# A change to a kernel

A Trainium2 kernel in Tile. Each change is traced through the code before it is run; then its result is given, and at the end why.

## The inputs

From the reference program:

~~~python
D_MODEL = 2048
BATCH = 1
SEQ = 512
DEPTH = 1
CTX_LEN = 256
GRID_W = 64
HEAD_DIM = 128
ATT_W = (3 * D_MODEL) // 4
N_Q_HEADS = ATT_W // HEAD_DIM
N_KV_HEADS = 4
Q_PER_KV = N_Q_HEADS // N_KV_HEADS
KV_W = N_KV_HEADS * HEAD_DIM
FNET_W = D_MODEL // 4
N_FNET_GROUPS = 4
FNET_GROUP = FNET_W // N_FNET_GROUPS
ROPE_THETA = 10000.0
ROPE_AXIS_DIM = HEAD_DIM // 2
ROPE_NFREQ = ROPE_AXIS_DIM // 2
Q_BLOCK = 128
EPS = 1e-6
OFF_Q = 0
OFF_K = OFF_Q + ATT_W
OFF_V = OFF_K + KV_W
OFF_ZA = OFF_V + KV_W
OFF_UB = OFF_ZA + ATT_W
OFF_ZB = OFF_UB + FNET_W
OFF_GA = OFF_ZB + FNET_W
OFF_GB = OFF_GA + D_MODEL
IN_W = OFF_GB + D_MODEL
R_ZA = 0
R_UB = OFF_UB - OFF_ZA
R_ZB = OFF_ZB - OFF_ZA
R_GA = OFF_GA - OFF_ZA
R_GB = OFF_GB - OFF_ZA
kernel_name = "hybrid_gqa_fnet_gated_dit_block"
_drawn_inputs = setup_inputs
def setup_inputs(seed: int = 0) -> dict:
    key = jax.random.key(seed)
    ks = jax.random.split(key, 16)
    f32 = jnp.float32
    nrm = lambda k, shape, s: jax.random.normal(k, shape, f32) * s
    return {
        "x": nrm(ks[0], (BATCH, SEQ, D_MODEL), 1.0),
        "c": nrm(ks[1], (BATCH, D_MODEL), 1.0),
        "ctx": nrm(ks[2], (BATCH, CTX_LEN, D_MODEL), 1.0),
        "c_ctx": nrm(ks[3], (D_MODEL,), 1.0),
        "w_ada": nrm(ks[4], (DEPTH, D_MODEL, 3 * D_MODEL), D_MODEL ** -0.5),
        "b_ada": nrm(ks[5], (DEPTH, 3 * D_MODEL), 0.01),
        "norm_g": 1.0 + nrm(ks[6], (DEPTH, D_MODEL), 0.01),
        "w_in": nrm(ks[7], (DEPTH, D_MODEL, IN_W), D_MODEL ** -0.5),
        "q_norm_g": 1.0 + nrm(ks[8], (DEPTH, HEAD_DIM), 0.01),
        "k_norm_g": 1.0 + nrm(ks[9], (DEPTH, HEAD_DIM), 0.01),
        "w_proj_a": nrm(ks[10], (DEPTH, ATT_W, D_MODEL), ATT_W ** -0.5),
        "w_proj_b": nrm(ks[11], (DEPTH, FNET_W, D_MODEL), FNET_W ** -0.5),
        "w_out": nrm(ks[12], (DEPTH, D_MODEL, D_MODEL), D_MODEL ** -0.5),
        "final_g": 1.0 + nrm(ks[13], (D_MODEL,), 0.01),
    }
def setup_inputs(seed=0):
    import zlib
    import numpy as np
    out = dict(_drawn_inputs(seed))
    spreads = {}
    factors = {'ctx': 5.043,
     'b_ada': 8.0,
     'norm_g': 8.0,
     'q_norm_g': 8.0,
     'k_norm_g': 8.0,
     'final_g': 5.567}
    for name, (base, spread) in spreads.items():
        noise = np.random.default_rng([zlib.crc32(name.encode()), seed]).standard_normal(out[name].shape)
        drawn = base * np.exp(spread * noise) if base else spread * noise
        out[name] = __import__('jax').numpy.asarray(drawn.astype(out[name].dtype))
    for name, factor in factors.items():
        out[name] = (out[name] * factor).astype(out[name].dtype)
    return out
~~~

## The kernel

This version passes the check below. Parts that the changes do not touch are left out, as marked.

~~~python
from contextlib import ExitStack
import numpy as np
import concourse.bass as bass
import concourse.tile as tile
from concourse import mybir
from concourse._compat import with_exitstack
from concourse.masks import make_identity
F32 = mybir.dt.float32
F32R = mybir.dt.float32r
ACT = mybir.ActivationFunctionType
ALU = mybir.AluOpType
AX = mybir.AxisListType
PSUM = bass.MemoryType.PSUM
DRAM = bass.MemoryType.DRAM
P = 128
D = 2048
T = 512
C = 256
KK = D // P
HD = 128
NH = 12
NKV = 4
GQ = NH // NKV
NKEY = T + C
KT = NKEY // P
EPS = 1e-6
GRID = 64
THETA = 10000.0
O_Q, O_K, O_V, O_ZA, O_UB, O_ZB, O_GA, O_GB, IN_W = 0, 1536, 2048, 2560, 4096, 4608, 5120, 7168, 9216
START = [O_UB + P * i for i in range(4)] + [O_ZB + P * i for i in range(4)] + [O_Q, O_Q + P]
NS = len(START)
GROUPS = [(0, 1), (1, 1), (2, 2), (4, 4), (8, 4), (12, 4)]
RAW = 4
HL = (3, 1)
FORMS = ("Z5", "S2", "S3", "S4")
CHAIN = ((0, 0), (0, 1), (1, 1), (1, 0))
PRODUCTS = (("P1", "A11", 0, "a"), ("Q5", "Z5", 1, "b"), ("P2", "A12", ((1, 0),), "a"), ("Q6", "S2", 2, "b"),
            ("P7", "S3", ((0, 1), (1, 1)), "c"), ("Q3", "S4", ((1, 1),), "b"), ("Q4", "A22", 3, "c"))
ONE_GROUP = ("P1", "Q5", "P2", "Q6", "P7", "Q3", "Q4")
BY_DVE_GATES, BY_DVE_OUT = (1,), ()
CHUNKS = (0, 2, 1, 3)
BRANCH_A, BRANCH_B = (0, 1, 2, 3, 4, 5), (6, 7)
def between(g, name, pc):
    f = {"P1": "Z5", "P2": "S2", "Q6": "S3", "P7": "S4"}.get(name)
    return [("form", f, pc - 1)] if f and g == 0 and pc in (1, 2) else []
XCH = [(0, 4), (4, 4), (8, 4), (12, 2), (14, 2)]
def start_pieces():
    off, r = 0, []
    for kb, nk in GROUPS:
        per = 8 // nk
        new = [(kb, nk, t, min(per, NS - t)) for t in range(0, NS, per)]
        new += [(kb + i, min(2, nk), -1, 4) for i in range(0, nk, 2)]
        for p in new:
            cols = p[1] * p[3] * P
            r.append((off, cols) + p)
            off += cols * P
    return r
@with_exitstack
def block_kernel(ctx, tc, xT, ctxT, x, c_row, w_ss, w_gate, vecs, qkg, rope, dft_c, dft_s,
                 w_start, w_kv, w_m, w_g, w_pab, w_o, final_g, out):
    nc = tc.nc
    sb = lambda name, bufs=1, side="left": ctx.enter_context(tc.tile_pool(name=name, bufs=bufs, side=side))
    def region(name, side="left", **kw):
        st = ExitStack()
        return st, st.enter_context(tc.tile_pool(name=name, bufs=1, side=side, **kw))
    const = sb("const")
    hm = sb("hm", KK)
    wp = sb("wp")
    bst, bpool = region("bpool", "right")
    q01 = bpool.tile([P, 2, T], F32, name="q01")
    rc = bpool.tile([P, C], F32, name="rc")
    dsc = ctx.enter_context(tc.tile_pool(name="dsc", bufs=1, space=DRAM))
    gs = dsc.tile([KK, P], F32, name="gs")
    yb_d = dsc.tile([2, 4, P, 2, 512], F32, name="yb_d")
    b_d = dsc.tile([2, P, 2, T], F32, name="b_d")
    at_d = dsc.tile([NH // 2, P, 2, T], F32, name="at_d")
    f_d = dsc.tile([4, P, 8, 256], F32, name="f_d")
    g_d = dsc.tile([2, 2, 4, P, 1024], F32, name="g_d")
    pss, ps = region("ps", None, space=PSUM)
    cnt = [0]
    def uid(s):
        cnt[0] += 1
        return f"{s}{cnt[0]}"
    def bank(shape=(P, 512)):
        return ps.tile(list(shape), F32, tag="b1", bufs=4, name=uid("pb"))
    def bank2():
        return ps.tile([P, 1024], F32, tag="b2", bufs=2, name=uid("pd"))
    def split_from(src, hi, lo):
        nc.scalar.activation(hi, src, ACT.Copy)
        nc.vector.tensor_tensor(lo, src, hi.bitcast(F32), op=ALU.subtract)
    todo, ahead = [], []
    chain, left = [], [0] * 4
    raw_pools, hl_pools = [(wp, RAW, "raw", RAW)], [wp] * HL[0]
    class Piece:
        def __init__(self, key, parts, cols, n, kind="wp", stage=None, pc=0, nxt=None, dst=None):
            self.key, self.parts, self.cols, self.n, self.kind = key, parts, cols, n, kind
            self.stage, self.pc, self.nxt, self.dst = stage, pc, nxt, dst
            self.raws, self.out, self.aside = [], None, False
    def stream(key, src, *a, **k):
        todo.append(Piece(key, src if isinstance(src, list) else [src], *a, **k))
    def start_load():
        e = todo[0]
        used = [p for a in ahead for p, _ in a.raws]
        free = [p for p in raw_pools for _ in range(p[1] - used.count(p))]
        if len(e.parts) > len(free) or e.stage == 0 and (not chain or left[e.pc]):
            return False
        todo.pop(0)
        for p, src in zip(free, e.parts):
            raw = p[0].tile([P, 1024], F32, tag=p[2], bufs=p[3], name=uid("wr"))[:, : e.cols]
            nc.sync.dma_start(raw, src)
            e.raws.append((p, raw))
        if e.stage == 0:
            nc.sync.dma_start(chain[e.pc], e.first)
            left[e.pc] = 1
        ahead.append(e)
        return True
    def load_more():
        while todo and len(ahead) < 8 and start_load():
            pass
    def hl_tiles():
        hl_pools.append(hl_pools.pop(0))
        pool = hl_pools[-1]
        return [pool.tile([P, 1024], F32R, tag=t, bufs=hl_pools.count(pool), name=uid("w" + t)) for t in ("hi", "lo")]
    def split_piece(e):
        if e.out is not None or e.kind == "raw":
            return
        raws = [r for _, r in e.raws]
        src = raws.pop(0) if e.stage is None else chain[e.pc]
        for r in raws:
            nc.vector.tensor_tensor(src, src, r, op=ALU.add)
        hi, lo = e.dst() if e.dst else hl_tiles()
        hi, lo = hi[:, : e.cols], lo[:, : e.cols]
        split_from(src, hi, lo)
        if e.nxt is not None:
            nc.gpsimd.dma_start(src, e.nxt, accum_op=ALU.add)
        if e.stage == 3:
            left[e.pc] = 0
        r = lambda t: t.rearrange("p (n m) -> p n m", n=e.n)
        e.out = (r(hi), r(lo))
    def get(key):
        load_more()
        turn = [e for e in ahead if not e.aside]
        assert turn[0].key == key, (turn[0].key, key)
        for e in turn[: len(hl_pools)]:
            split_piece(e)
        load_more()
        e = turn[0]
        ahead.remove(e)
        return e.raws[0][1] if e.kind == "raw" else e.out
    def get_aside(key):
        while not any(e.key == key for e in ahead):
            assert start_load(), key
        e = next(e for e in ahead if e.key == key)
        ahead.remove(e)
        return e.raws[0][1]
    def mm3(o, ah, al, bh, bl, start, stop, cont=False):
        nc.tensor.matmul(o, ah, bh, start=start, stop=False, skip_group_check=cont)
        nc.tensor.matmul(o, ah, bl, start=False, stop=False, skip_group_check=cont)
        nc.tensor.matmul(o, al, bh, start=False, stop=stop, skip_group_check=cont)
    ident = const.tile([P, P], F32, name="ident")
    make_identity(nc, ident)
    ones = const.tile([P, P], F32, name="ones")
    nc.vector.memset(ones, 1.0)
    mhalf = const.tile([P, 16], F32, name="mhalf")
    nc.vector.memset(mhalf, -0.5)
    eps_t = const.tile([P, 1], F32, name="eps_t")
    nc.vector.memset(eps_t, EPS)
    small = const.tile([P, 6 * KK], F32, name="small")
    nc.sync.dma_start(small, vecs)
    cvt, bada, ng = small[:, : 2 * KK], small[:, 2 * KK : 5 * KK], small[:, 5 * KK :]
    bsc1 = const.tile([P, KK], F32, name="bsc1")
    nc.vector.tensor_scalar(bsc1, bada[:, KK : 2 * KK], 1.0, None, op0=ALU.add)
    shift = const.tile([P, KK, 2], F32, name="shift")
    gain = const.tile([P, KK, 2], F32, name="gain")
    gcol = const.tile([P, KK], F32, name="gcol")
    gparts = const.tile([P, 2 * KK], F32, name="gparts")
    pairs = []
    hhi = [None] * KK
    hlo = [None] * KK
    for p in start_pieces():
        stream(("start", p), w_start[p[0] : p[0] + P * p[1]].rearrange("(p c) -> p c", p=P), p[1], p[2 + 1])
    for q in range(2):
        stream(("dfts", q), dft_s[:, q], 1024, 2, "raw")
    stream(("dftc", 0), dft_c, 256, 1, "raw")
    for w, half in ((0, 0), (0, 1), (1, 1)):
        for pc in range(8):
            stream(("kv", w, half, pc), w_kv[w, pc], 1024, 2)
    def stream_m(i):
        for h in range(2):
            stream(("m", i, h), w_m[i, h], 1024, 8)
    stream_m(10)
    fills = []
    for h in range(NH):
        if h + 2 < NH:
            fills.append(h)
        if h + 1 < NH:
            fills.append(11 + h)
    for i in fills:
        stream_m(i)
    tiles = lambda: [slot(fm, (1024,), F32R) for _ in range(2)]
    def stream_product(name, g, w, by_dve):
        what = next(p[2] for p in PRODUCTS if p[0] == name)
        for pc in range(4):
            key = (name, g, pc)
            if isinstance(what, tuple):
                stream(key, [w[a, b, pc] for a, b in what], 1024, 2)
            else:
                part = lambda i: w[CHAIN[i][0], CHAIN[i][1], pc]
                stream(key, [part(what)] if what in by_dve else [], 1024, 2, stage=what, pc=pc,
                       nxt=part(what + 1) if what < 3 and what + 1 not in by_dve else None)
                todo[-1].first = part(0)
            for f in between(g, name, pc):
                stream(f, f_d[FORMS.index(f[1]), :, 4 * f[2] : 4 * f[2] + 4, :].rearrange("p j c -> p (j c)"), 1024, 4,
                       dst=tiles)
    flat = lambda v: v.rearrange("p t c -> p (t c)")
    DONE = {"P2": (0, 0), "P7": (1, 1), "Q3": (0, 1), "Q4": (1, 0)}
    for i in range(2):
        stream(("b", i), flat(b_d[i]), 1024, 2, "raw")
    for j in CHUNKS:
        for pc in BRANCH_B:
            stream(("pab", j, pc), w_pab[j, pc], 1024, 2)
    for g in range(4):
        for name in ONE_GROUP:
            stream_product(name, g, w_g[g], BY_DVE_GATES)
            if g >= 2 and name in DONE:
                half, c = DONE[name]
                stream(("yb", half, 2 * (g % 2) + c), flat(yb_d[half, 2 * (g % 2) + c]), 1024, 2, "raw")
    S = {}
    nq = KK
    for n, j in enumerate(CHUNKS):
        for pc in BRANCH_A:
            if n == 0:
                stream(("src", pc), flat(at_d[pc]), 1024, 2, dst=tiles)
            stream(("pab", j, pc), w_pab[j, pc], 1024, 2)
            if 4 <= 6 * n + pc < 20:
                stream(("gate", nq), w_gate[nq], 1024, 1, "raw")
                nq += 1
    for c in range(2):
        for pc in range(8):
            stream(("o", 2 + c, pc), w_o[1, pc // 4, c, pc % 4], 1024, 2)
        for half in range(2):
            stream(("x", half, 2 + c), flat(x[half, 2 + c]), 1024, 1, "raw")
    for name in ONE_GROUP:
        stream_product(name, 4, w_o[0], BY_DVE_OUT)
        half, c = {"P2": (0, 0), "P7": (1, 1), "Q3": (1, 0)}.get(name, (0, 0))
        if name == "Q3":
            stream(("x", 0, 1), flat(x[0, 1]), 1024, 1, "raw")
            todo.insert(len(todo) - 5, todo.pop())
        if name in ("P2", "P7", "Q3"):
            stream(("x", half, c), flat(x[half, c]), 1024, 1, "raw")
    bbst, bbpool = region("bb", "right")
    bb = bbpool.tile([P, 4, T], F32, name="bb")
    pst, ppool = region("part", "right")
    part = ppool.tile([P, NS - 2, T], F32, name="part")
    vals = ppool.tile([P, 4, T], F32, name="vals")
    pt = lambda i: part[:, i, :] if i < NS - 2 else q01[:, i - NS + 2, :]
    pa, pap = region("pa", "right")
    xt = pap.tile([P, KK, T], F32, name="xt")
    def wada_load(kb, h):
        w = pap.tile([P, 8, 256], F32, tag="wada", bufs=4, name=uid("wa"))
        nc.sync.dma_start(w, w_ss[kb, :, 8 * h : 8 * h + 8, :])
        return w
    for a, n in XCH:
        nc.sync.dma_start(xt[:, a : a + n, :], xT[:, a : a + n, :])
    c2 = pap.tile([P, KK, 32], F32, name="c2")
    nc.vector.memset(c2, 0.0)
    rt = pap.tile([P, 1], F32, name="rt")
    ce = pap.tile([P, 2 * KK], F32, name="ce")
# ... lines 269 to 295 left out
    def make_h(hi, lo, src, rr, kb, j, pool, n):
        tmp = pool.tile([P, n], F32, tag="htmp", bufs=2, name=uid("ht"))
        nc.vector.scalar_tensor_tensor(tmp, src, gain[:, kb, j : j + 1], rr, op0=ALU.mult, op1=ALU.mult)
        nc.scalar.activation(hi, tmp, ACT.Identity, bias=shift[:, kb, j : j + 1])
        nc.vector.scalar_tensor_tensor(lo, tmp, shift[:, kb, j : j + 1], hi.bitcast(F32),
                                       op0=ALU.add, op1=ALU.subtract)
    def matvec(acc, pieces):
        kk = 0
        for w in pieces:
            for k in range(w.shape[1]):
                j = kk % 4
                nc.tensor.matmul(acc[32 * j : 32 * j + 32, :256], c2[:, kk, :], w[:, k, :],
                                 start=kk < 4, stop=kk >= KK - 4)
                kk += 1
    def columns(acc):
        o = pap.tile([P, 256], F32, tag="ada_o", bufs=2, name=uid("ado"))
        nc.vector.tensor_copy(o, acc[:, :256])
        sp = acc[:, 512:768]
        for i in range(2):
            nc.tensor.transpose(sp[:, P * i : P * i + P], o[:, P * i : P * i + P], ident)
        r = pap.tile([P, 2, 2], F32, tag="ada_r", bufs=2, name=uid("adr"))
        nc.vector.tensor_reduce(r, sp.rearrange("p (h g r) -> p h r g", h=2, g=4)[:, :, 0:2, :], axis=AX.X, op=ALU.add)
        return r
    def start_work():
        ends = {kb + nk for kb, nk in GROUPS}
        begins = {kb for kb, nk in GROUPS}
        def keep(dst, acc, first):
            if first:
                nc.scalar.copy(dst, acc)
            else:
                nc.vector.tensor_tensor(dst, acc, dst, op=ALU.add)
# ... lines 327 to 349 left out
    def modulation(kb):
        acc = bank2()
        matvec(acc, [wada.pop((kb, h), None) or wada_load(kb, h) for h in range(2)])
        sp = columns(acc)
        nc.vector.tensor_scalar(shift[:, kb, :], sp[:, 0, :], bada[:, kb : kb + 1], None, op0=ALU.add)
        nc.vector.tensor_scalar(gain[:, kb, :], sp[:, 1, :], bsc1[:, kb : kb + 1], ng[:, kb : kb + 1],
                                op0=ALU.add, op1=ALU.mult)
    rx = pap.tile([P, T], F32, name="rx")
    squares(lambda q: (xt[:, q, :], xt[:, q + 1, :]), T, rx, lambda: hm.tile([P, 2, T], F32, tag="h", name=uid("sq"))[:, 0, :])
# ... lines 359 to 361 left out
    for kb in range(KK):
        if kb:
            modulation(kb)
        if kb % 2 == 0:
            pairs.append([hm.tile([P, 2, T], F32R, tag="h", name=uid(n)) for n in ("hh", "hl")])
# ... lines 367 to 377 left out
    def silu_into(dst, z, tmp_pool):
        e = tmp_pool.tile([P, T], F32, tag="sil", bufs=1, name=uid("e"))
        nc.scalar.activation(e, z, ACT.Exp, scale=-1.0)
        nc.vector.tensor_scalar(e, e, 1.0, None, op0=ALU.add)
        nc.vector.reciprocal(e, e)
        nc.vector.tensor_tensor(dst, z, e, op=ALU.mult)
    def mtile(i, acc):
        for h in range(2):
            wh, wl = get(("m", i, h))
            for k in range(8):
                kk = 8 * h + k
                mm3(acc, wh[:, k, :], wl[:, k, :], hhi[kk], hlo[kk], kk == 0, kk == KK - 1)
                yield
    fn, fnp = region("fn")
    uh = fnp.tile([P, 4, T], F32R, name="uh")
    ul = fnp.tile([P, 4, T], F32R, name="ul")
    fch = fnp.tile([P, 2, 256], F32R, name="fch")
    fsq = fnp.tile([P, 2, 2, 2, T], F32R, name="fsq")
    def halves(g):
        u2 = fnp.tile([P, T], F32, tag="u2", bufs=2, name=uid("u2"))
        nc.vector.tensor_tensor(u2[:, :256], part[:, g, :256], part[:, g, 256:], op=ALU.add)
        nc.vector.tensor_tensor(u2[:, 256:], part[:, g, :256], part[:, g, 256:], op=ALU.subtract)
        split_from(u2, uh[:, g, :], ul[:, g, :])
# ... lines 401 to 403 left out
    raw = get(("dftc", 0))
# ... lines 405 to 407 left out
    AH = {}
    def channels(g):
        ah = fnp.tile([P, 4, 256], F32R, tag="ah", bufs=2, name=uid("ah"))
        al = fnp.tile([P, 4, 256], F32R, tag="al", bufs=2, name=uid("al"))
        for m2 in range(2):
            acc = bank()
            for i in range(2):
                mt = 2 * m2 + i
                s = slice(mt * P, (mt + 1) * P)
                mm3(acc[:, 256 * i : 256 * i + 256], uh[:, g, s], ul[:, g, s], fch[:, 0, :], fch[:, 1, :], True, True)
            split_from(acc.rearrange("p (i n) -> p i n", i=2), ah[:, 2 * m2 : 2 * m2 + 2, :], al[:, 2 * m2 : 2 * m2 + 2, :])
        AH[g] = ah, al
# ... lines 420 to 434 left out
    def ct_load(q):
        ct = crp.tile([P, 2, C], F32, tag="ct", bufs=2, name=uid("ct"))
        nc.sync.dma_start(ct, ctxT[:, q : q + 2, :])
        return ct[:, 0, :], ct[:, 1, :]
    def gate_b(g):
        z = part[:, 4 + g, :]
        e = fnp.tile([P, T], F32, tag="sil", bufs=2, name=uid("e"))
        nc.scalar.activation(e, z, ACT.Sigmoid)
        nc.vector.tensor_tensor(z, z, e, op=ALU.mult)
# ... lines 444 to 450 left out
    squares(ct_load, C, rc, lambda: crp.tile([P, C], F32, tag="sq", bufs=4, name=uid("sq")),
            crp.tile([P, C], F32, name="run"))
# ... lines 453 to 457 left out
    kvh = kvp.tile([P, NKV, 2, NKEY], F32R, name="kvh")
    kvl = kvp.tile([P, NKV, 2, NKEY], F32R, name="kvl")
# ... lines 460 to 465 left out
    hch = cpp.tile([P, KK, C], F32R, name="hch")
    hcl = cpp.tile([P, KK, C], F32R, name="hcl")
    kr, krp = region("kr")
    ropek = krp.tile([P, 2, 4, HD], F32, name="ropek")
    gt = krp.tile([P, 2, HD], F32, name="gt")
# ... lines 471 to 474 left out
    def context_rows(kb):
        ct = cpp.tile([P, 2, C], F32, tag="ct", bufs=2, name=uid("ct"))
        nc.sync.dma_start(ct, ctxT[:, kb : kb + 2, :])
        for i in range(2):
            make_h(hch[:, kb + i, :], hcl[:, kb + i, :], ct[:, i, :], rc, kb + i, 1, cpp, C)
    def head_rstd(src, pool):
        sq = pool.tile([P, 4, HD], F32, tag="sq", bufs=1, name=uid("sq"))
        nc.scalar.activation(sq, src, ACT.Square)
        ss = pool.tile([P, 4], F32, tag="ss", bufs=2, name=uid("ss"))
        nc.vector.tensor_reduce(ss, sq, axis=AX.X, op=ALU.add)
        nc.gpsimd.tensor_scalar(ss, ss, 1.0 / HD, EPS, op0=ALU.mult, op1=ALU.add)
        nc.gpsimd.tensor_tensor(ss, ss, mhalf[:, 0:4], op=ALU.pow)
        return ss
    def key_rows(acc, t):
        rr = head_rstd(acc, krp)
        kn = krp.tile([P, 4, HD], F32, tag="kn", bufs=1, name=uid("kn"))
        if t < 4:
            cosb = ropek[:, 0, t, None, :].broadcast_to([P, 4, HD])
            nc.vector.tensor_tensor(kn, acc, cosb, op=ALU.mult)
            t2 = krp.tile([P, 4, HD], F32, tag="sq", bufs=1, name=uid("t2"))
# ... lines 495 to 504 left out
    def key_turn(kn, t):
        s = slice(t * P, (t + 1) * P)
        tp = bank()
        for h in range(4):
            nc.tensor.transpose(tp[:, h * P : (h + 1) * P], kn[:, h, :], ident)
        split_from(tp.rearrange("p (h d) -> p h d", h=4), kvh[:, :, 0, s], kvl[:, :, 0, s])
# ... lines 511 to 515 left out
        for pc in range(8):
# ... lines 517 to 541 left out
    ats_, atp = region("atp")
    ropeq = atp.tile([P, 2, 4, HD], F32, name="ropeq")
    gq = atp.tile([P, 2, HD], F32, tag="sq", bufs=1, name="gq")
# ... lines 545 to 549 left out
    def silu_of_row(half, row, e):
        nc.gpsimd.dma_start(row, c_row[:, 1024 * half : 1024 * half + 1024].broadcast_to([P, 1024]))
        n = e[0].shape[-1]
        for i, t in enumerate(e):
            r = row[:, n * i : n * i + n]
            nc.scalar.activation(t, r, ACT.Sigmoid)
            nc.vector.tensor_tensor(r, r, t, op=ALU.mult)
        return row
    def gate_piece(q, row, w):
        nc.vector.scalar_tensor_tensor(w, w, 1.0, row, op0=ALU.mult, op1=ALU.mult, accum_out=gparts[:, q : q + 1])
    crow = silu_of_row(0, atp.tile([P, 1024], F32, name="crow"),
                       [atp.tile([P, T], F32, tag="hs", bufs=2, name=uid("cs")) for _ in range(2)])
    later = []
    qs, zs = {}, {}
    def q_first(h, qe):
# ... lines 565 to 569 left out
        qn = atp.tile([P, 4, HD], F32, tag="qn", bufs=1, name=uid("qn"))
        nc.vector.tensor_tensor(qn, v, ropeq[:, 0], op=ALU.mult)
        t2 = atp.tile([P, 4, HD], F32, tag="sq", bufs=1, name=uid("t2"))
# ... lines 573 to 577 left out
    def q_second(h, qn):
        tq = bank()
        for t in range(4):
            nc.tensor.transpose(tq[:, t * P : (t + 1) * P], qn[:, t, :], ident)
        qh = atp.tile([P, T], F32R, tag="qh", bufs=2, name=uid("qh"))
        ql = atp.tile([P, T], F32R, tag="ql", bufs=2, name=uid("ql"))
        split_from(tq, qh, ql)
        qs[h] = qh, ql
    def q_done(h, acc):
        qe = atp.tile([P, T], F32, tag="qn", bufs=1, name=uid("qe"))
        nc.scalar.copy(qe, acc)
        later.append([4, lambda: q_first(h, qe)])
    def z_done(h, acc):
        z = atp.tile([P, T], F32, tag="z", bufs=2, name=uid("z"))
        silu_into(z, acc, atp)
        zs[h] = z
    def pair(tag):
        return ps2.tile([P, 2, 512], F32, tag=tag, bufs=2, name=uid(tag))
    forms = {"A11": [(hhi[j][:, :256], hlo[j][:, :256]) for j in range(8)],
             "A12": [(hhi[j + 8][:, :256], hlo[j + 8][:, :256]) for j in range(8)],
             "A22": [(hhi[j + 8][:, 256:], hlo[j + 8][:, 256:]) for j in range(8)]}
    jobs = []
    def job():
        if jobs:
            jobs.pop(0)()
    class Group:
        def __init__(self, g, forms, new, done, tags, last=None):
            self.g, self.forms, self.new, self.done, self.tags, self.last = g, forms, new, done, tags, last
            self.acc, self.V = {}, None
        def mm(self, a, form, j, t, w, start, stop, cont=False):
            s = slice(t * P, (t + 1) * P)
            ah, al = self.forms[form][j]
            mm3(a[:, t, :], ah[:, s], al[:, s], w[0][:, j % 2, :], w[1][:, j % 2, :],
                start, stop, cont)
        def run(self, name):
            form, which = next((f, c) for n, f, _, c in PRODUCTS if n == name)
            start = which not in self.acc
            if start:
                self.acc[which] = pair(self.tags[which])
            a = self.acc[which]
            if name == "Q4" and self.last:
                return self.finish(a, form)
            for pc in range(4):
                w = get((name, self.g, pc))
                for k in range(2):
                    for t in range(2):
                        self.mm(a, form, 2 * pc + k, t, w, start and pc == 0 and k == 0,
                                pc == 3 and k == 1, cont=not start)
                for key in between(self.g, name, pc):
                    self.forms[key[1]][4 * key[2] : 4 * key[2] + 4] = rows4(*get(key))
                job()
            sub = lambda o, x, y: nc.vector.tensor_tensor(o, x, y, op=ALU.subtract)
            if name == "P1":
                self.X = self.new()
                nc.scalar.copy(self.X, a)
            elif name == "Q5":
                self.Y = self.new()
                nc.scalar.copy(self.Y, a)
            elif name == "P2":
                self.done(0, 0, a, None)
            elif name == "Q6":
                self.V = self.new()
                sub(self.V, a, self.X)
                sub(self.Y, self.V, self.Y)
            elif name == "P7":
                sub(self.V, self.V, a)
                self.done(1, 1, self.V, self.V)
            elif name == "Q3":
                if not self.last:
                    sub(self.X, a, self.X)
                self.done(0, 1, a if self.last else self.X, self.X)
            elif name == "Q4":
                sub(self.Y, a, self.Y)
                self.done(1, 0, self.Y, self.Y)
        def finish(self, a, form):
            w = []
            for t in range(2):
                for j in range(8):
                    if len(w) <= j // 2:
                        w.append(get(("Q4", self.g, j // 2)))
                        job()
                        job()
                    self.mm(a, form, j, t, w[j // 2], False, j == 7, cont=True)
                self.last(self.Y, a, t)
    def gate_done(half, c, v, t):
        t = new_ev() if t is None else t
        g = group.g
        nc.scalar.activation(t, v, ACT.Sigmoid)
        if g >= 2:
            yb = get(("yb", half, 2 * (g % 2) + c))
            nc.vector.tensor_tensor(flat(t), flat(t), yb, op=ALU.mult)
        nc.scalar.dma_start(g_d[g // 2, half, 2 * (g % 2) + c], t.rearrange("p t c -> p (t c)"))
    def filler():
        for i in fills:
            acc = bank()
            yield from mtile(i, acc)
            if i < 10:
                q_done(i + 2, acc)
            else:
                z_done(i - 10, acc)
        bsl = []
        for i in range(2):
            raw = get(("b", i)).rearrange("p (n a c) -> p n a c", n=2, a=2)
            for n in range(2):
                hi, lo = (v[:, :, 256:] for v in pairs[2 * i + n])
                split_from(raw[:, n], hi, lo)
                bsl.append((hi, lo))
        for j in CHUNKS:
            w = [get(("pab", j, pc)) for pc in BRANCH_B]
            for t in range(4):
                acc = bank()
                a, s = t // 2, slice((t % 2) * P, (t % 2) * P + P)
                for k in range(4):
                    hi, lo = bsl[k]
                    mm3(acc, hi[:, a, s], lo[:, a, s], w[k // 2][0][:, k % 2, :], w[k // 2][1][:, k % 2, :], k == 0, k == 3)
                    if k < 3:
                        yield
                y = atp.tile([P, T], F32, tag="hs", bufs=2, name=uid("yb"))
                nc.scalar.copy(y, acc)
                nc.gpsimd.dma_start(yb_d[a, j, :, t % 2, :], y)
                yield
    fl = filler()
    def fill(n):
        for _ in range(n):
            next(fl, None)
            for e in later:
                e[0] -= 1
            while later and later[0][0] <= 0:
                later.pop(0)[1]()
    q_first(0, q01[:, 0, :])
    acc = bank()
    for n, _ in enumerate(mtile(10, acc)):
        pass
    z_done(0, acc)
    fill(4)
    later.pop(0)[1]()
    q_first(1, q01[:, 1, :])
    fill(4)
    later.pop(0)[1]()
    def form_row(j):
        hs = []
        for kb in (j, j + 8):
            t = atp.tile([P, T], F32, tag="hs", bufs=2, name=uid("hs"))
            nc.vector.tensor_tensor(t, hhi[kb].bitcast(F32), hlo[kb].bitcast(F32), op=ALU.add)
            hs.append(t)
        a11, a21, a12, a22 = hs[0][:, :256], hs[0][:, 256:], hs[1][:, :256], hs[1][:, 256:]
        f = atp.tile([P, 4, 256], F32, tag="f4", bufs=1, name=uid("f4"))
        nc.vector.tensor_tensor(f[:, 0, :], a21, a22, op=ALU.subtract)
        nc.vector.tensor_tensor(f[:, 2, :], a11, a21, op=ALU.subtract)
        nc.vector.tensor_tensor(f[:, 1, :], f[:, 2, :], a22, op=ALU.add)
        nc.vector.tensor_tensor(f[:, 3, :], a12, f[:, 1, :], op=ALU.subtract)
        nc.gpsimd.dma_start(f_d[:, :, j, :].rearrange("f p c -> p f c"), f)
    ats, probs, pts = {}, {}, {}
    NSTEP = 4 * NH
    def scores(i):
# ... lines 733 to 737 left out
        for a, b in ((0, 512), (512, 768)):
            mm3(sc[:, a:b], qh[:, s], ql[:, s], kvh[:, g, 0, a:b], kvl[:, g, 0, a:b], True, True)
        mx = atp.tile([P, 4], F32, tag="mx", bufs=2, name=uid("mx"))
        nc.vector.tensor_reduce(mx[:, 0:1], sc[:, :NKEY], axis=AX.X, op=ALU.max, negate=True)
        p = atp.tile([P, NKEY], F32, tag="p", bufs=2, name=uid("p"))
# ... lines 743 to 746 left out
    def turn(i):
        p = probs.pop(i)
        tp = bank2()
        for k in range(KT):
            nc.tensor.transpose(tp[:, k * P : (k + 1) * P], p[:, k * P : (k + 1) * P], ident)
        if i % 2 == 0:
            pts[i // 2] = (atp.tile([P, KT, 256], F32R, tag="pth", bufs=1, name=uid("pth")),
                           atp.tile([P, KT, 256], F32R, tag="ptl", bufs=1, name=uid("ptl")))
        a, b = pts[i // 2]
        c = slice((i % 2) * P, (i % 2) * P + P)
        split_from(tp[:, :NKEY].rearrange("p (k q) -> p k q", k=KT), a[:, :, c], b[:, :, c])
    def values(half):
        h = half // 2
        g = h // GQ
        pth, ptl = pts.pop(half)
        av = bank()
        for k in range(KT):
            s = slice(k * P, (k + 1) * P)
            mm3(av[:, :256], kvh[:, g, 1, s], kvl[:, g, 1, s], pth[:, k, :], ptl[:, k, :], k == 0, k == KT - 1)
        if half % 2 == 0:
            ats[h] = atp.tile([P, T], F32, tag="at", bufs=2, name=uid("at"))
        c = slice(256 * (half % 2), 256 * (half % 2) + 256)
        nc.vector.tensor_tensor(ats[h][:, c], av[:, :256], zs[h][:, c], op=ALU.mult)
        if half % 2 == 1:
            nc.gpsimd.dma_start(at_d[h // 2, :, h % 2, :], ats[h])
    for i in range(NSTEP + 2):
        if i < NSTEP:
            scores(i)
        fill(4)
        if i % 2 == 1 and i >= 3:
            values((i - 3) // 2)
        if 1 <= i <= NSTEP:
            turn(i - 1)
        if i % 5 == 4 and i // 5 < 8:
            form_row(i // 5)
        if i < 3 * KK - 2 and i % 3 == 0:
            todo.insert(0, Piece(("gate", i // 3), [w_gate[i // 3]], 1024, 1, "raw"))
            todo[0].aside = True
        elif i < 3 * KK and i % 3 == 2:
            gate_piece(i // 3, crow, get_aside(("gate", i // 3)))
        fill(4 - i % 2)
    fill(64)
    ats_.close()
    kvs.close()
    bst.close()
    rp = ctx.enter_context(tc.tile_pool(name="rp", bufs=1, reuse_waits="tile"))
    def slot(pool, shape, dt=F32):
        return pool.tile([P] + list(shape), dt, tag="h" if pool is hm else "f", bufs=KK, name=uid("s"))
    chain += [rp.tile([P, 1024], F32, name=f"R{pc}") for pc in range(4)]
    wq = ctx.enter_context(tc.tile_pool(name="wq", bufs=1, reuse_waits="tile"))
    hl_pools += [wq] * HL[1]
    fm = ctx.enter_context(tc.tile_pool(name="fm", bufs=1, reuse_waits="tile"))
    evs, evp = region("evp", "right", reuse_waits="tile")
    raw_pools.append((evp, 2, "raw", 2))
    new_ev = lambda: evp.tile([P, 2, 512], F32, tag="ev", bufs=4, name=uid("ev"))
    rows4 = lambda hi, lo: [(hi[:, j, :], lo[:, j, :]) for j in range(4)]
    def split_form(src, pool):
        hi, lo = slot(pool, (4, 256), F32R), slot(pool, (4, 256), F32R)
        split_from(src, hi, lo)
        return rows4(hi, lo)
    for f in FORMS:
        forms[f] = [None] * 8
    pss.close()
    ps2 = ctx.enter_context(tc.tile_pool(name="ps2", bufs=1, space=PSUM, reuse_waits="tile"))
    for g in range(4):
        group = Group(g, forms, new_ev, gate_done, {"a": "x", "b": "y", "c": "x"})
        for name in ONE_GROUP:
            if g == 3 and name == "Q3":
                raw_pools.pop()
            group.run(name)
    evs.close()
    gs_, gp = region("gp", "right", reuse_waits="tile")
    def load_gate(which, half, j):
        t = gp.tile([P, 2, 512], F32, tag="gb" if which else "ga", bufs=4 if which else 2, name=uid("g"))
        nc.gpsimd.dma_start(t, g_d[which, half, j].rearrange("p (t c) -> p t c", t=2))
        return t
    raws, merged, mf, comb = {}, {}, {n: [None] * 8 for n in ("A11", "A21", "A12", "A22") + FORMS}, {}
    def turn_merged(j, i, tag, pool):
        tp = pair(tag)
        for b in range(2):
            for t in range(4):
                c = slice((2 * i + b) * P, (2 * i + b + 1) * P)
                nc.tensor.transpose(tp[:, b, t * P : (t + 1) * P], merged[j, t // 2][:, t % 2, c], ident)
        if i == 0:
            raws[j] = [slot(pool, (4, 256)) for _ in range(2)]
        for h in range(2):
            nc.scalar.copy(raws[j][h][:, 2 * i : 2 * i + 2, :], tp[:, :, 256 * h : 256 * h + 256])
    def form(name, h):
        pool = hm if name in ("A11", "A21", "S2", "S3", "S4", "Z5") or (name, h) == ("A12", 0) else fm
        (a11, a21), (a12, a22) = raws[h], raws.get(h + 2, (None, None))
        if name in ("Z5", "S2"):
            comb[name, h] = slot(hm, (4, 256))
        if name == "Z5":
            nc.vector.tensor_tensor(comb[name, h], a21, a22, op=ALU.subtract)
            nc.vector.tensor_tensor(a21, a11, a21, op=ALU.subtract)
        elif name == "S2":
            nc.vector.tensor_tensor(comb[name, h], a21, a22, op=ALU.add)
            nc.vector.tensor_tensor(a12, a12, comb[name, h], op=ALU.subtract)
        src = {"A11": a11, "A21": a21, "A12": a12, "A22": a22, "S3": a21, "S4": a12}.get(name)
        mf[name][4 * h : 4 * h + 4] = split_form(comb[name, h] if src is None else src, pool)
    crow = silu_of_row(1, slot(fm, (1024,)), [slot(fm, (1024,))])
    nq = KK
    for n, j in enumerate(CHUNKS):
        gb = [load_gate(1, h, j) for h in range(2)]
        ga = [load_gate(0, h, j) for h in range(2)]
        accs = [pair("yx"[n % 2]) for _ in range(2)]
        if n == 0:
            raw_pools.append((hm, 3, "h", KK))
        elif n == 3:
            raw_pools.pop()
        for pc in BRANCH_A:
            if n == 0:
                S[pc] = get(("src", pc))
            wh, wl = get(("pab", j, pc))
            if 4 <= 6 * n + pc < 20:
                gate_piece(nq, crow, get(("gate", nq)))
                nq += 1
                if nq == 2 * KK:
                    nc.vector.tensor_tensor(gcol, gparts[:, :KK], gparts[:, KK:], op=ALU.add)
                    nc.vector.tensor_tensor(gcol, gcol, bada[:, 2 * KK :], op=ALU.add)
                    nc.gpsimd.dma_start(gs.rearrange("k p -> p k"), gcol)
            sh, sl = S[pc]
            for t in range(4):
                s = slice(t * P, (t + 1) * P)
                for k in range(2):
                    mm3(accs[t // 2][:, t % 2, :], sh[:, k, s], sl[:, k, s], wh[:, k, :], wl[:, k, :],
                        pc == 0 and k == 0, pc == BRANCH_A[-1] and k == 1)
            if pc:
                job()
# ... lines 876 to 879 left out
        for i in range(2):
            jobs.append(lambda j=j, i=i, n=n: turn_merged(j, i, "yx"[n % 2], fm if n == 3 else hm))
        jobs += [[lambda: form("A11", 0), lambda: form("A21", 0)], [lambda: form("A12", 0)],
                 [lambda: form("A11", 1), lambda: form("A21", 1)], []][n]
    o, gates, fgs = {}, {}, {}
    def load_rows(g):
        for l, src in ((gates, gs.rearrange("(o k) p -> o (k p)", o=1)), (fgs, final_g)):
            l[g] = slot(fm, (2, 512))
            nc.scalar.dma_start(l[g], src[:, 1024 * g : 1024 * g + 1024].broadcast_to([P, 1024]))
    row = lambda l, j: l[j // 2][:, j % 2, None, :].broadcast_to([P, 2, 512])
    ssq = const.tile([P, 4, 5], F32, name="ssq")
    nc.vector.memset(ssq, 0.0)
    new_o = lambda: slot(fm, (2, 512))
    def squares_of(v, t, i):
        tmp = slot(fm, (1024,))[:, : v.shape[-1]]
        nc.scalar.activation(tmp, v, ACT.Square, accum_out=ssq[:, t, i : i + 1])
    def finish_chunk(half, j):
        t = o[half, j]
        for i in range(2):
            squares_of(t[:, i, :], 2 * half + i, j)
        nc.vector.tensor_tensor(t, t, row(fgs, j), op=ALU.mult)
    def prepare(t, half, j):
        o[half, j] = t
        nc.vector.tensor_tensor(t, t, row(gates, j), op=ALU.mult)
        nc.vector.tensor_tensor(t, get_x(half, j), t, op=ALU.subtract)
# ... lines 905 to 919 left out
    def get_x(half, j):
        return get(("x", half, j)).rearrange("p (t c) -> p t c", t=2)
    def rms(t):
        r = const.tile([P, 2], F32, tag="r", bufs=4, name=uid("r"))
        nc.vector.tensor_reduce(r[:, 0:1], ssq[:, t, :], axis=AX.X, op=ALU.add)
        nc.scalar.activation(r[:, 1:2], r[:, 0:1], ACT.Sqrt, bias=eps_t[:, 0:1], scale=1.0 / D)
        nc.vector.reciprocal(r[:, 1:2], r[:, 1:2])
        return r[:, 1:2]
    def store(t, j, q=None):
        (q or nc.sync).dma_start(out[t * P : (t + 1) * P, 512 * j : 512 * j + 512], o[t // 2, j][:, t % 2, :])
    def scale_early(t):
        r = rms(t)
        for j in (2, 3, 0, 1):
            v = o[0, j][:, t, :]
            if j == 1:
                nc.vector.scalar_tensor_tensor(v, v, r, fgs[0][:, 1, :], op0=ALU.mult, op1=ALU.mult)
            elif j == 2:
                nc.vector.tensor_scalar(v, v, r, None, op0=ALU.mult)
            else:
                nc.scalar.mul(v, v, r)
            store(t, j)
    def last(Y, a, t):
        while jobs:
            job()
        tok = 2 + t
        tmp = slot(fm, (2, 512))[:, 0, :]
        for lo, i in ((0, 0), (256, 4)):
            c = slice(lo, lo + 256)
            nc.vector.tensor_tensor(tmp[:, c], a[:, t, c], gates[0][:, 0, c], op=ALU.mult)
            nc.vector.tensor_tensor(Y[:, t, c], tmp[:, c], Y[:, t, c], op=ALU.add)
# ... lines 950 to 959 left out
        store(tok, 0)
    jobs.insert(0, lambda: form("A22", 0))
    jobs += [lambda: load_rows(1), lambda: form("A12", 1), lambda: form("A22", 1)]
    for c in range(2):
        accs = [pair("yx"[c]) for _ in range(2)]
        for pc in range(8):
            wh, wl = get(("o", 2 + c, pc))
            for t in range(4):
                s = slice((t % 2) * P, (t % 2) * P + P)
                for k in range(2):
                    j = 2 * pc + k
                    ah, al = mf["A%d%d" % (t // 2 + 1, j // 8 + 1)][j % 8]
                    mm3(accs[t // 2][:, t % 2, :], ah[:, s], al[:, s], wh[:, k, :], wl[:, k, :], j == 0, j == KK - 1)
            job()
            if (c, pc) == (0, 2):
                gs_.close()
                opst, op = region("op", "right", reuse_waits="tile")
                raw_pools.append((op, 2, "raw", 2))
            if c == 1 and pc == 4:
                jobs += [lambda: form("Z5", 0), lambda: form("Z5", 1), lambda: load_rows(0)]
        for half in range(2):
            out_done(half, 2 + c, accs[half], None)
    last_group = Group(4, mf, new_o, out_done, {"a": "y", "b": "x", "c": "y"}, last)
    for name in ONE_GROUP:
        if name == "Q5":
            jobs += [lambda: form("S2", 0), lambda: form("S2", 1)]
        elif name == "P2":
            jobs += [lambda: form("S3", 0), lambda: form("S3", 1)]
        elif name == "Q6":
            jobs += [lambda: form("S4", 0), lambda: form("S4", 1)]
        elif name == "Q3":
            prepare(last_group.X, 0, 1)
        elif name == "Q4":
            prepare(last_group.Y, 1, 0)
        last_group.run(name)
# ... lines 995 to 997 left out
def _constants():
# ... lines 999 to 1011 left out
    dft_s = np.stack([np.cos(a), np.sin(a)]).reshape(2, 2, P, T).transpose(2, 0, 1, 3).reshape(P, 2, 2 * T).astype(np.float32)
    return np.ascontiguousarray(rope), np.ascontiguousarray(dft_c), np.ascontiguousarray(dft_s)
def _layout(x, c, ctx, c_ctx, w_ada, b_ada, norm_g, w_in, q_norm_g, k_norm_g, w_proj_a, w_proj_b, w_out, final_g):
    A = lambda v: np.ascontiguousarray(v)
    x, ctx, w_ada, w_in = (np.asarray(v)[0] for v in (x, ctx, w_ada, w_in))
    w_pa, w_pb, w_o = (np.asarray(v)[0] for v in (w_proj_a, w_proj_b, w_out))
    col = lambda v: np.asarray(v).reshape(KK, P).T
# ... lines 1019 to 1035 left out
    cols = lambda kb, nk, o, n: w3[kb : kb + nk, :, o : o + n].transpose(1, 0, 2)
# ... lines 1037 to 1044 left out
    def chunks(w):
        w = w.reshape(8, 2, P, -1, 512).transpose(3, 0, 2, 1, 4)
        return w.reshape(w.shape[0], 8, P, 1024)
# ... lines 1048 to 1054 left out
def kernel(**inputs):
    import concourse.bacc as bacc
    from concourse.bass_utils import run_bass_kernel_spmd
    arrays = _layout(**inputs)
    nc = bacc.Bacc("TRN2", target_bir_lowering=False, num_devices=1, dynamic_dma_scratch_size=4096)
    aps = {k: nc.dram_tensor(f"in_{k}", v.shape, mybir.dt.from_np(v.dtype), kind="ExternalInput").ap()
           for k, v in arrays.items()}
    out = nc.dram_tensor("out_y", (T, D), F32, kind="ExternalOutput").ap()
    with tile.TileContext(nc) as tc:
        block_kernel(tc, **aps, out=out)
    r = run_bass_kernel_spmd(nc, [{f"in_{k}": v for k, v in arrays.items()}], core_ids=[0])
    return r.results[0]["out_y"].reshape(1, T, D)
~~~

## The check

Each version is built for the chip and then run in the instruction-level simulator with its race detector on. The run must end, and the outputs must be finite and agree with the reference within bounds. A version can fail by a data race, a semaphore race, a deadlock, NaN or inf, wrong values, a read of memory that it has not written, or a refusal by the build. The simulator fills memory that was never written with NaN and refuses most reads of bytes that still belong to an earlier tile. Tile gives a tile its slot at its first write; tiles of one tag take their slots in the order in which the code first writes them, while other ready work may be reordered; a deadlock over slots is found when the kernel is built. The race detector takes semaphore waits and drains, with what follows from them, as order. Queue order serves between TensorE's matmuls and transposes, except in the row-tile case below; on another engine it does not order a compute instruction's write after an earlier compute instruction's read, whatever the distance. It also counts as data races, when nothing orders them, two engines on one PSUM bank and 32-partition quadrant, reads included; two matmuls from different row tiles of one tiling mode into one bank and quadrant; and two Pool instructions in which different Q7 cores both read or both write the same 16 partitions, the cores being counted from each operand's start partition. A wait on an engine's compute instruction covers its earlier compute instructions. Most reads of SBUF or PSUM bytes last written under another tensor's name are refused, padding included.

## Change 1, to the kernel above

~~~diff
--- before.py
+++ after.py
@@ -31,7 +31,7 @@
 NS = len(START)
 GROUPS = [(0, 1), (1, 1), (2, 2), (4, 4), (8, 4), (12, 4)]
 RAW = 4
-HL = (3, 1)
+HL, MORE_HL = 3, 2
 FORMS = ("Z5", "S2", "S3", "S4")
 CHAIN = ((0, 0), (0, 1), (1, 1), (1, 0))
 PRODUCTS = (("P1", "A11", 0, "a"), ("Q5", "Z5", 1, "b"), ("P2", "A12", ((1, 0),), "a"), ("Q6", "S2", 2, "b"),
@@ -42,7 +42,7 @@
 BRANCH_A, BRANCH_B = (0, 1, 2, 3, 4, 5), (6, 7)
 def between(g, name, pc):
     f = {"P1": "Z5", "P2": "S2", "Q6": "S3", "P7": "S4"}.get(name)
-    return [("form", f, pc - 1)] if f and g == 0 and pc in (1, 2) else []
+    return [(f, pc - 1)] if f and g == 0 and pc in (1, 2) else []
 XCH = [(0, 4), (4, 4), (8, 4), (12, 2), (14, 2)]
 def start_pieces():
     off, r = 0, []
@@ -90,7 +90,7 @@
         nc.vector.tensor_tensor(lo, src, hi.bitcast(F32), op=ALU.subtract)
     todo, ahead = [], []
     chain, left = [], [0] * 4
-    raw_pools, hl_pools = [(wp, RAW, "raw", RAW)], [wp] * HL[0]
+    raw_pools, hl_pools = [(wp, RAW, "raw", RAW)], [wp] * HL
     class Piece:
         def __init__(self, key, parts, cols, n, kind="wp", stage=None, pc=0, nxt=None, dst=None):
             self.key, self.parts, self.cols, self.n, self.kind = key, parts, cols, n, kind
@@ -117,9 +117,16 @@
     def load_more():
         while todo and len(ahead) < 8 and start_load():
             pass
+    class Halves:
+        def __init__(self, parts):
+            self.parts = parts
+        def __getitem__(self, i):
+            return self.parts[i[1]]
     def hl_tiles():
         hl_pools.append(hl_pools.pop(0))
         pool = hl_pools[-1]
+        if isinstance(pool, int):
+            return [Halves([pairs[2 * pool + k][i][:, :, 256:] for k in range(2)]) for i in range(2)]
         return [pool.tile([P, 1024], F32R, tag=t, bufs=hl_pools.count(pool), name=uid("w" + t)) for t in ("hi", "lo")]
     def split_piece(e):
         if e.out is not None or e.kind == "raw":
@@ -129,13 +136,17 @@
         for r in raws:
             nc.vector.tensor_tensor(src, src, r, op=ALU.add)
         hi, lo = e.dst() if e.dst else hl_tiles()
-        hi, lo = hi[:, : e.cols], lo[:, : e.cols]
-        split_from(src, hi, lo)
+        if isinstance(hi, Halves):
+            for k in range(2):
+                split_from(src[:, 512 * k : 512 * k + 512].rearrange("p (a c) -> p a c", a=2), hi.parts[k], lo.parts[k])
+        else:
+            hi, lo = hi[:, : e.cols], lo[:, : e.cols]
+            split_from(src, hi, lo)
         if e.nxt is not None:
             nc.gpsimd.dma_start(src, e.nxt, accum_op=ALU.add)
         if e.stage == 3:
             left[e.pc] = 0
-        r = lambda t: t.rearrange("p (n m) -> p n m", n=e.n)
+        r = lambda t: t if isinstance(t, Halves) else t.rearrange("p (n m) -> p n m", n=e.n)
         e.out = (r(hi), r(lo))
     def get(key):
         load_more()
@@ -209,9 +220,6 @@
                 stream(key, [part(what)] if what in by_dve else [], 1024, 2, stage=what, pc=pc,
                        nxt=part(what + 1) if what < 3 and what + 1 not in by_dve else None)
                 todo[-1].first = part(0)
-            for f in between(g, name, pc):
-                stream(f, f_d[FORMS.index(f[1]), :, 4 * f[2] : 4 * f[2] + 4, :].rearrange("p j c -> p (j c)"), 1024, 4,
-                       dst=tiles)
     flat = lambda v: v.rearrange("p t c -> p (t c)")
     DONE = {"P2": (0, 0), "P7": (1, 1), "Q3": (0, 1), "Q4": (1, 0)}
     for i in range(2):
@@ -234,6 +242,7 @@
             stream(("pab", j, pc), w_pab[j, pc], 1024, 2)
             if 4 <= 6 * n + pc < 20:
                 stream(("gate", nq), w_gate[nq], 1024, 1, "raw")
+                todo[-1].aside = True
                 nq += 1
     for c in range(2):
         for pc in range(8):
@@ -623,8 +632,8 @@
                     for t in range(2):
                         self.mm(a, form, 2 * pc + k, t, w, start and pc == 0 and k == 0,
                                 pc == 3 and k == 1, cont=not start)
-                for key in between(self.g, name, pc):
-                    self.forms[key[1]][4 * key[2] : 4 * key[2] + 4] = rows4(*get(key))
+                for f, h in between(self.g, name, pc):
+                    self.forms[f][4 * h : 4 * h + 4] = split_form(whole.pop((f, h)), fm)
                 job()
             sub = lambda o, x, y: nc.vector.tensor_tensor(o, x, y, op=ALU.subtract)
             if name == "P1":
@@ -692,10 +701,11 @@
                     mm3(acc, hi[:, a, s], lo[:, a, s], w[k // 2][0][:, k % 2, :], w[k // 2][1][:, k % 2, :], k == 0, k == 3)
                     if k < 3:
                         yield
-                y = atp.tile([P, T], F32, tag="hs", bufs=2, name=uid("yb"))
+                y = new_yb()
                 nc.scalar.copy(y, acc)
                 nc.gpsimd.dma_start(yb_d[a, j, :, t % 2, :], y)
                 yield
+    new_yb = lambda: atp.tile([P, T], F32, tag="hs", bufs=2, name=uid("yb"))
     fl = filler()
     def fill(n):
         for _ in range(n):
@@ -785,7 +795,6 @@
         elif i < 3 * KK and i % 3 == 2:
             gate_piece(i // 3, crow, get_aside(("gate", i // 3)))
         fill(4 - i % 2)
-    fill(64)
     ats_.close()
     kvs.close()
     bst.close()
@@ -793,26 +802,34 @@
     def slot(pool, shape, dt=F32):
         return pool.tile([P] + list(shape), dt, tag="h" if pool is hm else "f", bufs=KK, name=uid("s"))
     chain += [rp.tile([P, 1024], F32, name=f"R{pc}") for pc in range(4)]
-    wq = ctx.enter_context(tc.tile_pool(name="wq", bufs=1, reuse_waits="tile"))
-    hl_pools += [wq] * HL[1]
+    raw_pools.append((rp, 2, "raw", 2))
     fm = ctx.enter_context(tc.tile_pool(name="fm", bufs=1, reuse_waits="tile"))
     evs, evp = region("evp", "right", reuse_waits="tile")
     raw_pools.append((evp, 2, "raw", 2))
     new_ev = lambda: evp.tile([P, 2, 512], F32, tag="ev", bufs=4, name=uid("ev"))
+    new_yb = lambda: new_ev()[:, 0, :]
     rows4 = lambda hi, lo: [(hi[:, j, :], lo[:, j, :]) for j in range(4)]
     def split_form(src, pool):
         hi, lo = slot(pool, (4, 256), F32R), slot(pool, (4, 256), F32R)
         split_from(src, hi, lo)
         return rows4(hi, lo)
-    for f in FORMS:
+    whole = {}
+    for i, f in enumerate(FORMS):
         forms[f] = [None] * 8
+        for h in range(2):
+            whole[f, h] = slot(fm, (4, 256)) if (i, h) < (3, 1) else new_ev().rearrange("p t (j c) -> p (t j) c", j=2)
+            nc.gpsimd.dma_start(whole[f, h], f_d[i, :, 4 * h : 4 * h + 4, :])
+    fill(64)
     pss.close()
     ps2 = ctx.enter_context(tc.tile_pool(name="ps2", bufs=1, space=PSUM, reuse_waits="tile"))
     for g in range(4):
         group = Group(g, forms, new_ev, gate_done, {"a": "x", "b": "y", "c": "x"})
         for name in ONE_GROUP:
-            if g == 3 and name == "Q3":
+            if (g, name) == (0, "Q5"):
+                hl_pools += range(MORE_HL)
+            elif (g, name) == (3, "Q3"):
                 raw_pools.pop()
+                hl_pools[:] = [p for p in hl_pools if not isinstance(p, int)]
             group.run(name)
     evs.close()
     gs_, gp = region("gp", "right", reuse_waits="tile")
@@ -858,8 +875,8 @@
             if n == 0:
                 S[pc] = get(("src", pc))
             wh, wl = get(("pab", j, pc))
-            if 4 <= 6 * n + pc < 20:
-                gate_piece(nq, crow, get(("gate", nq)))
+            if 5 <= 6 * n + pc < 21:
+                gate_piece(nq, crow, get_aside(("gate", nq)))
                 nq += 1
                 if nq == 2 * KK:
                     nc.vector.tensor_tensor(gcol, gparts[:, :KK], gparts[:, KK:], op=ALU.add)
@@ -974,7 +991,7 @@
             if (c, pc) == (0, 2):
                 gs_.close()
                 opst, op = region("op", "right", reuse_waits="tile")
-                raw_pools.append((op, 2, "raw", 2))
+                hl_pools.append(op)
             if c == 1 and pc == 4:
                 jobs += [lambda: form("Z5", 0), lambda: form("Z5", 1), lambda: load_rows(0)]
         for half in range(2):
~~~

### Trace

1. The diff, hunk by hunk.
   - `HL, MORE_HL = 3, 2`: `hl_pools` starts with three `wp` entries.
   - `between` returns `(f, pc - 1)`.
   - `Halves`, `hl_tiles`, `split_piece`: integer entries put a weight piece into the columns `256:` of four `pairs` tiles.
   - Form pieces leave the stream; late gate pieces become `aside`.
   - `run` splits `whole` tiles into `fm`.
   - `new_yb` replaces the direct `atp` tile; `fill(64)` moves below the new pools.
   - `wq` (`hi`, `lo`) goes; `rp` gains two `raw` slots.
   - Eight `whole` loads: seven in `fm`, one in `evp`.
   - The integers enter at (0, Q5) and leave at (3, Q3).
   - Late gates are consumed one index later; `op` holds `hi`/`lo` instead of two raws.

2. Space. `wq` held 4 KiB for `hi` and 4 KiB for `lo`, and `rp` gains 2 × 4 KiB. `op` had 2 × 4 KiB raw and now has `hi` and `lo` with `hl_pools.count(op)` = 1, again 8 KiB. `wp` keeps three of each. No growth.

3. Does the moved `fill(64)` use anything already closed? The filler has 21 × 16 = 336 yields for `mtile`, then 4 × 4 × 4 = 64, so 400. Before the move point, 8 + 50 × 4 + 25 × 4 + 25 × 3 = 383 are taken, so 17 are left. By then every `q_done`/`z_done` has been issued and `later` is drained. What remains reads `bsl` (`hm`), `wp` weights, `yb_d`, and `bank()` from `ps`, which closes afterwards at `pss.close()`. The output tile is `new_yb()`, rebound to `new_ev()[:, 0, :]`; the closure reads the current binding, so no new `atp` tile is made. The shape [P, 512] matches `acc`.

4. Early prefetch: `chain` is filled before `fill(64)`, so P1 pieces can load and split during it. `left` is zero for each pc, and R0..R3 are written by `nc.sync.dma_start(chain[e.pc], e.first)` before `split_from` reads them. For stage 0, `nxt` is None because 1 is in `BY_DVE_GATES`. Region reuse waits only on attention work emitted earlier, which depends on none of these loads.

5. `fm` slots, 16. Seven `whole` tiles come first; (0,0) to (3,0) compare below (3,1). The k-th split needs 2k new slots in total while 8 − k `whole` tiles are still live, the current one included: k + 8, so 9 for k = 1, 15 for k = 7. For k = 8 the source is in `evp`, so 16 form tiles and no `whole`: exactly 16. The split order Z5, S2, S3, S4 equals the load order. No slot cycle.

6. `evp` tag `ev`, 4 slots. The `whole` tile for (S4, 1) lives until P7 pc 2 of group 0. The `yb` tiles of the fill rotate over the other three, each freed by its DMA. In group 0: X, Y and `whole`, then P2's `t`, freed by its store, then V in that slot. V's write waits for that DMA, which waits only on `nc.scalar.activation(t, v, ...)`. Four suffice. The view `"p t (j c) -> p (t j) c"` has strides 512 and 256, so it merges to [P, 4, 256], the shape of `f_d[i, :, 4 * h : 4 * h + 4, :]`. `form_row` wrote all eight rows of every form (i up to 39), and Tile tracks the DRAM tile.

7. Are the borrowed halves free? Integer 0 takes `pairs` 0 and 1, integer 1 takes 2 and 3: kb 0..7, columns 256 and up. `forms` uses A11 (kb 0..7, `:256`), A12 and A22 (kb 8..15). `form_row` read A21 in the loop, and `bsl` has its last matmul in `fill(64)`, before (0, Q5). Disjoint from live data.

8. Can a half be overwritten before its matmul is emitted? No slot guards it, so program order must. With five entries, `get` of piece n splits up to n + 4; the previous occupant of the last of these is n − 1, whose matmuls are emitted before `get(n)`. A `yb` raw piece in the window only shortens it. At Q5 the first three new splits take `wp`: Q5 pc 2, Q5 pc 3, P2 pc 0. Q5 pc 3 reuses the slot of Q5 pc 0, whose matmuls are emitted afterwards. Could that deadlock? The matmul needs its own finished split and a `y` pair, nothing behind the waiting split, and other ready work may go ahead. Closed. After (3, Q3) no half is rewritten, and pieces already split keep theirs.

9. Layout. `src[:, 512 * k : 512 * k + 512]` viewed as a=2, c=256 goes to `parts[k]`; `w[0][:, j % 2, :]` gives `parts[j % 2]`, so the 512 columns keep their order. The moving operand is now [P, 2, 256] against the [P, 512] `a[:, t, :]`. It has 512 columns, and its partitions come from dim 0 with later dims stepping inside the row, which the Trainium skill's SBUF page permits. Whether the builder demands equal ranks is not shown; element counts agree. The split's ACT write and its `bitcast` on a sliced F32R view have the same form as the `bsl` split.

10. Late gates. Gate 16 is streamed after pab index 4 and consumed at index 5; gate 31 after 19, consumed at 20, so both counts are 16. At index i + 1, `get(("pab", ...))` has loaded a later entry, so the gate is in `ahead`. `turn` skips asides, so the key assertion holds. The raw is read by `gate_piece` before any further load. `gcol` completes at index 20, before `load_rows` reads `gs`.

11. Pops. The order is `wp`, `rp`, `evp`; `raw_pools.pop()` at (3, Q3) removes `evp`. At most eight pieces are ahead: four Q3, one `yb`, three Q4, all consumed before `evs.close()`. Later `hm` is appended and popped as the last entry. `hm` slots wait for group 3's matmuls, all emitted earlier. `fm` in the merge: 12 for src, `crow`, its scratch, two for n = 3: 16 at most.

12. In `finish`, four Q4 pieces are held at once with `hl_pools` of length four (three `wp`, one `op`), and no weight piece follows. It fits. `_layout`, `out_done` and `last` are partly unseen; nothing printed makes the change depend on their hidden lines.

13. Forecast: a pass. The riskiest access is the rewriting of the `pairs` halves, closed by the window `turn[: len(hl_pools)]` matching the five-entry rotation. The leftover doubt is the builder's view of the [P, 2, 256] moving operand, then a slot cycle found at build time.

Verdict before the run: it passes the check (chance of passing: 77 in 100).

### Result

The version passed the check. It also gave the right result on a Trainium2 chip.

## Why change 1 passed

A near version deadlocked:

~~~text
DeadlockException: Deadlock detected!
Tile whi1783_10953 (needed by I-10955, InstActivation from kernel.py::89) is waiting for a slot of tag 'hi' of pool 'wp' (bufs=3); all of that tag's slots are held by whi1772_10890, whi1779_10938, whi1781_10943.
If the tiles on a line above must be live at the same time, raise bufs= for their tag or give some of them another tag.
  line 1080, in kernel: with tile.TileContext(nc) as tc:
~~~

From that version to this one:

~~~diff
--- before.py
+++ after.py
@@ -992,5 +992,5 @@
                 gs_.close()
                 opst, op = region("op", "right", reuse_waits="tile")
-                raw_pools.append((op, 2, "raw", 2))
+                hl_pools.append(op)
             if c == 1 and pc == 4:
                 jobs += [lambda: form("Z5", 0), lambda: form("Z5", 1), lambda: load_rows(0)]
~~~

The tightest place is `finish`, run by `last_group` for `Q4`. It calls `w.append(get(("Q4", self.g, j // 2)))` four times while `t` is 0, then reads all four pairs again for `t` equal to 1. So four `hi`/`lo` pairs are live together: the fourth is needed at `j` = 6 of the first pass, and the first is last read in the second pass.

With `wq` gone, `wp` offers three, since `hl_pools.count(pool)` is 3. `hl_pools.append(op)` supplies the fourth. The rotation over three `wp` entries and one `op` gives four consecutive weight pieces one slot each; the `x` pieces are raw and take none.

The near version put `op` into `raw_pools` instead. Its message names tag `hi` of pool `wp` (bufs=3), three holders, and a waiting `InstActivation`, which is the ACT copy of `split_from`. The holders are likely the `Q4` pieces 0 to 2 and the waiting tile piece 3; the message prints only generated names. The rule comes from the message and the code: tiles live together need as many slots.

The trace in hindsight. The forecast was right. Step 12 decided it: four `Q4` pieces held at once against three `wp` slots plus one in `op`. The near version's deadlock is the case that this count excludes. Step 13 nevertheless ranked the `pairs` halves as the riskiest access.

The counts recompute: 400 yields with 383 taken and 17 left, `k + 8` slots in `fm`, 16 gates, and 4 + 1 + 3 pieces ahead. No step's conclusion is false here; step 3 only lists `yb_d` among what the rest of the filler reads, while `nc.gpsimd.dma_start(yb_d[a, j, :, t % 2, :], y)` writes it.

The result settles step 9's doubt about the [P, 2, 256] moving operand, and step 13's about a slot cycle. The hidden parts of `_layout`, `out_done` and `last`, left open in step 12, did no harm.

To carry over. When a change removes or moves slots of a rotating weight buffer, find the loop that keeps the most pieces for a second pass and count its simultaneous tiles against the slots available at that point.
